# A change to a kernel

A Trainium2 kernel in raw Bass. Each change is traced through the code before it is run; then its result is given, and at the end why.

## The inputs

From the reference program:

~~~python
D_MODEL = 1024
BATCH = 1
SEQ = 128
DEPTH = 2
DEC_BATCH = 1
DEC_SEQ = 512
PAST_LEN = 128
GRID_W = 64
HEAD_DIM = 64
N_Q_HEADS = 8
N_KV_HEADS = 2
Q_PER_KV = N_Q_HEADS // N_KV_HEADS
ATTN_W = N_Q_HEADS * HEAD_DIM
KV_W = N_KV_HEADS * HEAD_DIM
WINDOW = 128
BLOCK = 128
ATTN_SCALE = 0.125
ROPE_THETA = 10000.0
NEG = -1e30
RWKV_HEADS = 4
RWKV_W = RWKV_HEADS * HEAD_DIM
DECAY_RANK = 64
ICLR_RANK = 64
GATE_RANK = 128
SHIFT_WIDTH = 3
DECAY_SCALE = 0.6065306597126334
GN_EPS = 64e-5
RWKV_IN_W = 3 * RWKV_W + GATE_RANK + 2 * DECAY_RANK + 2 * ICLR_RANK
RWKV_SPLITS = (RWKV_W, 2 * RWKV_W, 3 * RWKV_W, 3 * RWKV_W + GATE_RANK,
               3 * RWKV_W + GATE_RANK + 2 * DECAY_RANK)
FNET_GROUPS = 4
FNET_W = FNET_GROUPS * HEAD_DIM
MIX_W = ATTN_W + RWKV_W + FNET_W
IN_W = ATTN_W + 2 * KV_W + RWKV_IN_W + FNET_W
IN_SPLITS = (ATTN_W, ATTN_W + KV_W, ATTN_W + 2 * KV_W, ATTN_W + 2 * KV_W + RWKV_IN_W)
D_FF = -(-8 * D_MODEL // (3 * 256)) * 256
RMS_EPS = 1e-6
~~~

The reference program's inputs, by name, type and shape:

~~~text
x_prompt: float32 [1, 128, 1024]
x_sample: float32 [1, 512, 1024]
cache_k: float32 [1, 2, 128, 2, 64]
cache_v: float32 [1, 2, 128, 2, 64]
state_rwkv: float32 [1, 2, 2, 4, 64, 64]
c: float32 [1, 1024]
c_ctx: float32 [1024]
w_ada: float32 [2, 1024, 6144]
b_ada: float32 [2, 6144]
norm_mix_g: float32 [2, 1024]
norm_ffn_g: float32 [2, 1024]
w_in: float32 [2, 1024, 2176]
w_out: float32 [2, 1024, 1024]
attn_sink: float32 [2, 8]
rwkv_shift_w: float32 [2, 3, 1152]
rwkv_w0: float32 [2, 2, 256]
rwkv_w_up: float32 [2, 2, 64, 256]
rwkv_a0: float32 [2, 2, 256]
rwkv_a_up: float32 [2, 2, 64, 256]
rwkv_g_up: float32 [2, 128, 256]
rwkv_k_k: float32 [2, 256]
rwkv_k_a: float32 [2, 256]
rwkv_r_k: float32 [2, 4, 64]
rwkv_ln_g: float32 [2, 256]
rwkv_ln_b: float32 [2, 256]
ffn_w_in: float32 [2, 1024, 5632]
ffn_w_out: float32 [2, 2816, 1024]
norm_final_g: float32 [1024]
~~~

## The kernel

This version passes the check below. Parts that the changes do not touch are left out, as marked.

~~~python
import math
import numpy as np
import concourse.bass as bass
from concourse import mybir
from contextlib import ExitStack
D = 1024
NC_ = 128
NL = 512
T = NL + NC_
DEPTH = 2
KT = D // 128
DFF = 2816
# ... lines 13 to 70 left out
ADA_BLOCK = (0, 2, 1, 3) + tuple(range(4, 12))
NH = NL // 2
# ... lines 73 to 137 left out
GROUPS = latent_groups(0) + [[(0, 0, 0, 4), (2, 1, 0, 4), (1, 0, 1, 4), (3, 1, 1, 4)]] + latent_groups(1)
NPAIR = sum(len(g) for g in GROUPS)
def chain_steps(group):
    per_chain = {}
    for p, ht, d, t in group:
# ... lines 143 to 158 left out
    for g, group in enumerate(GROUPS):
        for p, ht, d, t in group:
            if g in (0, CTX_GROUP, 3):
                cur[(ht, d)] = (0, None)
        for (p, ht, d, t, hf, ck) in chain_steps(group):
# ... lines 164 to 176 left out
    def __init__(self, sem, per_layer, primed=0):
        self.sem, self.per, self.made, self.primed = sem, per_layer, 0, primed
# ... lines 179 to 181 left out
    def upto(self, l, n):
        assert l * self.per + n + self.primed > 0
        return l * self.per + n + self.primed
# ... lines 185 to 190 left out
        self.eng, self.sem, self.n = eng, sem, 0
# ... lines 192 to 195 left out
def build(nc, I, O):
# ... lines 197 to 201 left out
    MUL, ADD, SUB, MAX = ALU.mult, ALU.add, ALU.subtract, ALU.max
    ctx = ExitStack()
    with ctx:
        def sb(name, shape):
            return ctx.enter_context(nc.sbuf_tensor(name, shape, f32))
        signals = {}
        def sig(name, per, primed=0):
            s = Signal(ctx.enter_context(nc.semaphore(name)), per, primed)
            signals[name] = s
            return s
        def sem(name):
            return ctx.enter_context(nc.semaphore(name))
        x = sb("x", [128, KT, T])
        ring = sb("ring", [128, SLOTS, SLOT_W])
        def over(name, shape, dt):
            with nc.sbuf_tensor(name, shape, dt) as t_:
# ... lines 218 to 225 left out
        masks = sb("masks", [128, 2, 256])
# ... lines 227 to 260 left out
        with nc.sbuf_tensor("h", [128, KT, T], f32) as h, nc.sbuf_tensor("mix", [128, 25736], f32) as mix:
            pass
        def sbr(name, shape):
            return ctx.enter_context(nc.sbuf_tensor(name, shape, f32r))
        with ExitStack() as part:
            def sbp(name, shape):
                return part.enter_context(nc.sbuf_tensor(name, shape, f32r))
# ... lines 268 to 288 left out
        def mixv(at, n):
            return mix[:, at:at + n]
        def rows(at, n):
            return mix[:, at:at + n * T].rearrange("p (a t) -> p a t", t=T)
# ... lines 293 to 300 left out
        raw = mix[:, E0:E0 + 1286].rearrange("p (a t) -> p a t", t=643)
# ... lines 302 to 304 left out
        PB = 16006
        PW = 2272
        pb = [PB + PW * p for p in range(4)]
        KK1 = mixv(25736 - T, T)
        assert pb[3] + 2176 <= 25736 - T
        TOK = [mix[:, b:b + 512].rearrange("p (a t) -> p a t", a=4) for b in pb]
        def heads(at):
# ... lines 312 to 322 stand in the diff
        NT, N2T, N4I = pure_and_unit(1792), pure_and_unit(512), heads(2048)
        LP = [mix[:, b + 768:b + 1280].rearrange("p (h a t) -> p h a t", h=2, a=4) for b in pb]
# ... lines 325 to 336 stand in the diff
        cx_table = mixv(24714, 256)
        chan_table, cos_table = dft_rows[:, 0:512], dft_rows[:, 512:512 + 2 * (NH + 1)]
        sin_table = dft_rows[:, 1026:1026 + 2 * (NH - 1)]
        turned_in = mix[:, 24200:24200 + 2 * NH].rearrange("p (a t) -> p a t", a=2)
        RAW_W = 516
        Pm = mix[:, PB:PB + 6 * RAW_W].rearrange("p (m g t) -> p m g t", m=3, g=2)
        PT = mix[:, PB + 6 * RAW_W:PB + 6 * RAW_W + 4096].rearrange("p (m c g t) -> p m c g t", m=4, c=4, g=2)
        dg = mix[:, PB + 6 * RAW_W + 4096:PB + 6 * RAW_W + 4608].rearrange("p (m g t) -> p m g t", m=2, g=2)
# ... lines 345 to 356 left out
        xin = mix[:, 0:5 * D].rearrange("p (a t) -> p a t", a=5)
        crow = mix[0:16, 5 * D:5 * D + 128]
        xo = mix[:, 3840:3840 + 5 * D].rearrange("p (a t) -> p a t", a=5)
        grow = mix[:, 3840 + 5 * D:3840 + 6 * D]
        PS = ctx.enter_context(nc.psum_tensor("PS", [128, 8, 512], f32))
        ps = [PS[:, i, :] for i in range(8)]
# ... lines 363 to 423 left out
        ctx_zero = sig("ctx_zero", 1)
        n2 = NPAIR
        s0_ps = sig("s0_ps", 4, primed=1)
# ... lines 427 to 434 stand in the diff
        st_ps, st_sb = sig("st_ps", nstep), sig("st_sb", nstep)
        y_ps, y_sb = sig("y_ps", n2), sig("y_sb", n2)
        fin_ps, fin_sb, fin_st = sig("fin_ps", 1), sig("fin_sb", 1), sig("fin_st", 128)
# ... lines 438 to 456 left out
        ld_grow, xo_ps, xo_sb, rcol_ps, rcol_sb = (sem(x_) for x_ in ("ld_grow", "xo_ps", "xo_sb", "rcol_ps", "rcol_sb"))
# ... lines 458 to 474 left out
        def unit_weights(l, u):
# ... lines 476 to 480 left out
            elif u == NPROJ:
                parts = [rows_[:, 0:2, :].rearrange("p a t -> p (a t)")[:, 0:nk * 128].rearrange("p (k c) -> p k c", k=nk)
                         for rows_ in (row_lo[:, 13:15, :], in_lo[:, 4:6, :])]
            else:
                if u < NPROJ:
                    flat = (win0, win1)[u % 2].rearrange("p i c -> p (i c)")
                elif u == FFN0 + 2:
                    flat = wsplit
                elif u < FFN0 + 2 * NPLAIN:
# ... lines 490 to 494 left out
        def fast_slot(si, q):
            part = part_of(si)
            n = 7 * (si - FAST[part]) + q
            at = (n if part == 0 else n - 2) % 5
            if at < 3:
                both_ = [wsplit[:, 2048 - 1024 * at + 512 * i:2560 - 1024 * at + 512 * i].rearrange(
                    "p (k c) -> p k c", k=4) for i in range(2)]
            else:
                both_ = [(h_hi, h_lo)[at - 3][:, 0:4, TH + 128 * i:TH + 128 * i + 128] for i in range(2)]
# ... lines 504 to 512 left out
        def fast_in(q):
            first, second, left, right = slice(0, 4), slice(4, 8), slice(0, TH), slice(TH, T)
            own_, k, c = {A11: (0, first, left), A12: (0, second, left), S2_: (1, second, right), S1_: (1, first, left),
                          S3_: (1, first, right), S4_: (0, second, right), A22: (1, second, left)}[q]
            hi, lo = ((h_hi, h_lo), (T_hi, T_lo))[own_]
# ... lines 518 to 520 left out
        def params(e, l):
            e.wait_ge(par_ready.sem, par_ready.upto(l, 0))
            def prm(at, n, src):
                e.dma_start(prow[at:at + n, :], src.rearrange("(a p) -> a p", p=128)).then_inc(ld_prow[l], 16)
# ... lines 525 to 539 left out
        def _(e):
# ... lines 541 to 567 left out
            for n, (l, kind, i) in enumerate(CHUNKS):
# ... lines 569 to 601 left out
                elif kind in ("k", "v", "fn"):
                    c0 = {"k": 512, "v": 640, "fn": 1920 + 128 * i}[kind]
                    e.dma_start(dst[:, :, 0:128], src(I["w_in"], c0, 128)).then_inc(done, 16)
                elif kind == "wo":
# ... lines 606 to 613 left out
                elif kind == "f1":
# ... lines 615 to 631 left out
        def _(e):
# ... lines 633 to 641 left out
            for l in range(DEPTH):
# ... lines 643 to 648 left out
                if l == 0:
                    e.dma_start(masks[:, :, :], I["t_masks"]).then_inc(ld_tab, 16)
# ... lines 651 to 684 left out
                def by_r_and_rate(t):
                    e.wait_ge(exps_ready.sem, exps_ready.upto(l, t + 1))
                    taken(e, l, ("kinv", t))
                    rb = ush[:, t:t + 1, :].to_broadcast([128, 2, T])
                    kb = rate[t].unsqueeze(1).to_broadcast([128, 2, T])
                    H, A_, R_, K_, B_ = row_of[t]
                    nc.gpsimd.tensor_tensor(H[:, R_:R_ + 2, :], H[:, R_:R_ + 2, :], rb, MUL)
# ... lines 692 to 701 stand in the diff
                state_in(1)
                for g in range(1, 4):
                    unit_diagonals(g)
# ... lines 705 to 727 left out
        def _(e):
# ... lines 729 to 747 left out
            def spread(lat, cx, v):
                for at, n, c in ((0, QW, 0), (QW, QW, 1), (2 * QW, QW, 2), (3 * QW, NL - 3 * QW, 3), (NL, NC_, 3)):
                    w = mats[:, 5 + c, :]
                    out = cx[:, at - NL:at - NL + n] if at >= NL else lat[:, at:at + n]
                    last = mm(out, w, v[:, at - QW * c:at - QW * c + n], start=True, stop=True)
                return last
            for l in range(DEPTH):
# ... lines 755 to 782 left out
                def last_part(k):
# ... lines 784 to 787 left out
                    if k in PAIR_ENDS or k >= KT - 2:
                        for at, c0, step in ((0, 0, 128), (128, NL, 0)):
                            for c in range(4):
                                last = mm(ps[5][32 * c:32 * c + 32, at:at + 128], onesD[:, 0:32],
                                          sq[:, k % 2, c0 + step * c:c0 + step * c + 128],
                                          start=(k == 1 and at == 0), stop=(k == KT - 1), skip_group_check=True)
# ... lines 794 to 820 left out
                def ada_cols(j, la):
                    e.wait_ge(mrow_sb.sem, mrow_sb.upto(la, j + 1))
                    bank, at = (ps[4], 8 * ADA_BLOCK[j]) if j < 4 else (ps[5], 8 * j)
# ... lines 824 to 1028 left out
                def attention(first, last_pair, items_before):
                    for q_ in range(2):
                        e.wait_ge(acc_free[q_].sem, acc_free[q_].upto(l, (items_before + 1 - q_) // 2))
                    def scores(m):
# ... lines 1033 to 1035 left out
                        at = 0
                        for kind, t, nt in key_runs(b):
                            w = 128 * nt
                            for g in range(2):
                                r = slice(64 * g, 64 * g + 64)
                                src = kcT[r, :] if kind == "cache" else kt[r, 128 * t:128 * t + w]
                                last = mm(ps[2 * (m % 2) + g][:, at:at + w], qt[r, j, 128 * b:128 * b + 128], src,
                                          start=True, stop=True)
                            at += w
# ... lines 1045 to 1056 left out
                    def values(m):
# ... lines 1058 to 1063 left out
                        for c, (kind, t) in enumerate(tiles):
# ... lines 1065 to 1091 left out
                def recurrence(first, last_group, items_before, pairs_before):
# ... lines 1093 to 1096 left out
                    def products(g, n):
                        p, ht, d, t = GROUPS[g][n]
                        H, A_, R_, K_, B_ = row_of[ht]
                        e.wait_ge(tok_sb.sem, tok_sb.upto(l, 4 * g + n + 1))
# ... lines 1101 to 1112 stand in the diff
                        if g in (0, 3) and p == 3:
                            e.wait_ge(s0_sb.sem, s0_sb.upto(l, 2 * ht + 2))
                        if g == 3 and p == 3:
                            e.wait_ge(fin_sb.sem, fin_sb.upto(l, 1))
                        c = slice(128 * t, 128 * t + 128)
                        b0, b1 = ps[2 * p], ps[2 * p + 1]
                        tr(b0[:, 256:384], H[:, A_ + d, c], ident)
                        tr(b0[:, 384:512], H[:, K_ + d, c], ident)
                        tr(b1[:, 256:384], H[:, B_ + d, c], ident)
# ... lines 1122 to 1134 stand in the diff
                    for g in range(first, last_group):
                        group = GROUPS[g]
                        ng = len(group)
                        base = ng * g
                        for ht in sorted({q[1] for q in group}):
                            e.wait_ge(scaled_ready.sem, scaled_ready.upto(l, ht + 1))
                            e.wait_ge(ar_done.sem, ar_done.upto(l, ht + 1))
                        if g > first:
                            e.wait_ge(st_sb.sem, st_sb.upto(l, nchain[0]))
                            e.wait_ge(y_sb.sem, y_sb.upto(l, base))
# ... lines 1145 to 1150 left out
                        if g in (0, 3):
                            state_in(group[0][1])
                        for n in range(ahead_, ng):
# ... lines 1154 to 1160 left out
                        for n in range(1, ng):
                            squares(g, n)
                        gx = 6 * base
                        def copied(rnd, n):
                            e.wait_ge(left_sb.sem, left_sb.upto(l, gx + (rnd - 1) * ng + n + 1))
                        twos = [[(n, group[n][0], n % 2) for n in two_] for two_ in ((0, 1), (2, 3))]
                        def sides(there, i):
                            hd, ck, cs, os = halves[i]
                            return hd, (os if there else cs), cs, slice(64 * hd, 64 * hd + 64)
                        for two_ in twos:
                            for n, p, there in two_:
                                copied(1, n)
                            for i in range(4):
                                for n, p, there in two_:
                                    hd, far, own_, c = sides(there, i)
                                    last = mm(ps[2 * p + 1][far, c], D2T[p][own_, hd, :], D2[p][own_, 0, hd, :],
                                              start=True, stop=True)
                                    if i == 3:
                                        last.then_inc(right_ps(), 1)
                            for n, p, there in two_:
                                e.wait_ge(diag_sb.sem, diag_sb.upto(l, base + n + 1))
                            for i in range(4):
                                for n, p, there in two_:
                                    hd, far, own_, c = sides(there, i)
                                    last = mm(ps[2 * p][far, c], D2[p][own_, 1, hd, :], E1D[p][own_, hd, :],
# ... lines 1186 to 1188 left out
                        for two_ in twos:
                            for n, p, there in two_:
                                copied(2, n)
# ... lines 1192 to 1201 stand in the diff
                                    last = mm(ps[2 * p][own_, c], LP[p][own_, hd, KA, :], TOK[p][own_, tV, c],
                                              start=True, stop=True)
                                    if i == 3:
                                        last.then_inc(left_ps(), 1)
                        for two_ in twos:
                            for n, p, there in two_:
                                copied(3, n)
                            for i in range(4):
                                for n, p, there in two_:
                                    hd, far, own_, c = sides(there, i)
                                    last = mm(ps[2 * p + 1][far, c], FAR[p][own_, hd, :], Y_[p][own_, hd, :],
                                              start=True, stop=True)
                                    if i == 3:
                                        last.then_inc(right_ps(), 1)
                            for i in range(4):
                                for n, p, there in two_:
                                    hd, far, own_, c = sides(there, i)
                                    last = mm(ps[2 * p][far, 192 * hd:192 * hd + 192], Y_[p][own_, hd, :],
                                              a_w1_and_far(p, own_, hd), start=True, stop=True)
                                    if i == 3:
                                        last.then_inc(left_ps(), 1)
                        for two_ in twos:
                            for n, p, there in two_:
                                copied(4, n)
                            for i in range(4):
                                for n, p, there in two_:
                                    hd, far, own_, c = sides(there, i)
                                    last = mm(ps[2 * p + 1][own_, c], NN[p][far, hd, :], NT[p][far, 0, hd, :],
                                              start=True, stop=True)
                                    if i == 3:
                                        last.then_inc(right_ps(), 1)
                            for i in range(4):
                                for n, p, there in two_:
                                    hd, far, own_, c = sides(there, i)
                                    mm(ps[2 * p][own_, 192 * hd + 128:192 * hd + 192], NT[p][far, 0, hd, :],
                                       NN[p][far, hd, :], start=True, stop=True)
                            for i in range(4):
                                for n, p, there in two_:
                                    hd, far, own_, c = sides(there, i)
                                    last = mm(ps[2 * p][own_, 192 * hd:192 * hd + 128], NT[p][far, 1, hd, :],
                                              VV[p][far, hd, :], start=True, stop=True)
                                    if i == 3:
                                        last.then_inc(left_ps(), 1)
                        for two_ in twos:
                            for n, p, there in two_:
                                copied(5, n)
                            for i in range(4):
                                for n, p, there in two_:
                                    hd, far, own_, c = sides(there, i)
                                    last = mm(ps[2 * p + 1][far, c], NN[p][own_, hd, :], N2T[p][own_, 0, hd, :],
                                              start=True, stop=True)
                                    if i == 3:
                                        last.then_inc(right_ps(), 1)
                            for i in range(4):
                                for n, p, there in two_:
                                    hd, far, own_, c = sides(there, i)
                                    last = mm(ps[2 * p][far, 192 * hd:192 * hd + 128], N2T[p][own_, 1, hd, :],
                                              VV[p][own_, hd, :], start=True, stop=True)
                                    if i == 3:
                                        last.then_inc(left_ps(), 1)
                        for two_ in twos:
                            for n, p, there in two_:
                                copied(6, n)
                            for i in range(4):
                                for n, p, there in two_:
                                    hd, far, own_, c = sides(there, i)
                                    last = mm(ps[2 * p][own_, 128 * hd:128 * hd + 128], N4I[p][far, hd, :],
                                              VV[p][far, hd, :], start=True, stop=True)
                                    if i == 3:
# ... lines 1271 to 1276 stand in the diff
                                mm(b[o, 0:128], UG[p][r, hd, 0, :], b_and_br(p, r, hd), start=True, stop=True)
                            for o, hd, b, r, ho in quads:
                                mm(b[o, 128:192], TOK[p][r, tK, ho], TOK[p][r, tV, ho], start=True, stop=False)
                            for o, hd, b, r, ho in quads:
                                mm(b[o, 128:192], TOK[p][r, tB, ho], UG[p][r, hd, 1, :], start=False, stop=True)
                            for o, hd, b, r, ho in quads:
                                mm(b[o, 192:256], TOK[p][r, tV, ho], LP[p][r, hd, KR, :], start=True, stop=False,
                                   skip_group_check=True)
                            for o, hd, b, r, ho in quads:
                                last = mm(b[o, 192:256], UG[p][r, hd, 1, :], LP[p][r, hd, BR, :], start=False,
# ... lines 1287 to 1289 left out
                        order = y_order(group)
                        for i, (p, ht, d, t, hf, ck) in enumerate(chain_steps(group)):
                            n = [q[0] for q in group].index(p)
                            e.wait_ge(qmn_sb.sem, qmn_sb.upto(l, base + n + 1))
# ... lines 1294 to 1296 left out
                            elif need is None:
# ... lines 1298 to 1312 left out
                            if g in (0, 3) and i in (4, 5):
                                n = i - 4
                                assert GROUPS[g + 1][n][0] == order[n][0]
                                e.wait_ge(y_sb.sem, y_sb.upto(l, base + n + 1))
# ... lines 1317 to 1321 left out
                    e.wait_ge(y_sb.sem, y_sb.upto(l, len(GROUPS[0]) * last_group))
                recurrence(0, CTX_GROUP, ITEM_AT[("out", 0)], NATT_A)
                attention(NATT_A, NATT, ITEM_AT[("out", 0)])
                recurrence(CTX_GROUP, len(GROUPS), ITEM_AT[("out", 0)], NATT)
# ... lines 1326 to 1402 left out
        def _(e):
# ... lines 1404 to 1431 left out
            for l in range(DEPTH):
# ... lines 1433 to 1518 left out
                def lora_sigmoid(kind, t):
                    for d in range(2):
                        free, lat, cx = ready((kind, t, d))
                        at = (PR_W0 if kind == "w" else PR_A0) + 2 * d + t
# ... lines 1523 to 1543 left out
                def prep_exp(t, part):
# ... lines 1545 to 1549 left out
                    elif part == 1:
# ... lines 1551 to 1609 left out
                def recurrence(first, last_group):
                    for g in range(first, last_group):
                        group = GROUPS[g]
                        ng = len(group)
                        base = ng * g
# ... lines 1615 to 1618 left out
                        for d in range(2) if g in (0, 3) else ():
                            ht = group[0][1]
                            e.wait_ge(s0_ps.sem, s0_ps.upto(l, 2 * ht + 2))
                            ck = 0 if d == 0 else LCH - 1
                            act(St[ht][:, d, 0, :], ps[7][:, 64 * d:64 * d + 64], ACT.Copy,
                                scale=emid[:, ht, d, ck:ck + 1]).then_inc(s0_sb(), 1)
                        def tokens(n):
                            p = group[n][0]
# ... lines 1627 to 1639 stand in the diff
                            else:
                                act(VV[p], got[:, :, 0:128], ACT.Copy).then_inc(left_sb(), 1)
                        for n in range(ng):
                            tokens(n)
                        if g == 3:
                            row_split(ROW_EARLY[0])
                            row_split(ROW_EARLY[1])
                        if g == 4:
# ... lines 1648 to 1654 stand in the diff
                            e.wait_ge(ug_ps.sem, ug_ps.upto(l, base + n + 1))
                            act(UG[p].rearrange("p h a t -> p (h a t)"), ps[2 * p][:, 0:256],
                                ACT.Copy).then_inc(ug_sb(), 1)
# ... lines 1658 to 1665 left out
                recurrence(CTX_GROUP, len(GROUPS))
# ... lines 1667 to 1681 left out
                for k in range(KT):
                    if k + 2 < KT:
                        weight_high(NPROJ + k + 2)
                    elif k == KT - 1:
# ... lines 1686 to 1699 left out
                for k in range(KT):
                    e.wait_ge(hl_ready.sem, hl_ready.upto(l, KT + k + 1))
                    for s, (a, b) in enumerate(STREAMS):
# ... lines 1703 to 1715 left out
                def block_high(si, q):
# ... lines 1717 to 1720 left out
                    elif part == 0 and n > 0:
                        e.wait_ge(acc_ready.sem, acc_ready.upto(l, ITEM_AT[("gate" if n < 3 else "up", 1)] + 1))
                    elif part > 0 and n < 2:
                        e.wait_ge(sp_done.sem, sp_done.upto(l, 7 * si))
                    elif part > 0:
# ... lines 1726 to 1732 left out
                def block_ahead(si, q, step):
                    n = 7 * si + q + step
# ... lines 1735 to 1809 left out
        def _(e):
# ... lines 1811 to 1877 left out
            for l in range(DEPTH):
# ... lines 1879 to 1934 left out
                def prep(t, step):
# ... lines 1936 to 1938 left out
                    H, A_, R_, K_, B_ = row_of[t]
# ... lines 1940 to 1984 left out
                    elif step == 12:
                        V.tensor_tensor(H[:, A_:A_ + 2, :], H[:, A_:A_ + 2, :],
                                        rate[t].unsqueeze(1).to_broadcast([128, 2, T]), MUL).then_inc(ar_done(), 1)
# ... lines 1988 to 1999 left out
                for step in ("forward", "backward", 1, 2, 3, 4):
                    prep(0, step)
# ... lines 2002 to 2007 left out
                for step in range(5, 11):
                    prep(0, step)
                def attention(first, last_pair, between):
                    def softmax_in(m):
# ... lines 2012 to 2017 left out
                        V.tensor_copy(Pm[:, m % 3, :, 0:1], nsink[:, j:8:4].unsqueeze(2))
# ... lines 2019 to 2022 left out
                    def inverse(m):
# ... lines 2024 to 2028 left out
                        V.tensor_tensor(dg[:, m % 2, :, :], ident.unsqueeze(1).to_broadcast([128, 2, 128]),
                                        den[:, b % 2, j, :].unsqueeze(2).to_broadcast([128, 2, 128]),
# ... lines 2031 to 2039 left out
                    for m in range(first, last_pair + 3):
# ... lines 2041 to 2046 left out
                        if m - first in between:
                            kind, step = between[m - first]
                            kind(step)
# ... lines 2050 to 2053 left out
                own.after(V.tensor_tensor(mod[:, 16:48, :], ps[5][:, 32:96].rearrange("p (m s) -> p m s", s=2),
                                          par[:, PR_ADA + 16:PR_ADA + 48].unsqueeze(2).to_broadcast([128, 32, 2]), ADD))
                gains(l, 1)
                def second(step):
                    prep(1, step)
# ... lines 2059 to 2072 left out
                def recurrence(first, last_group):
                    for g in range(first, last_group):
                        group = GROUPS[g]
                        ng = len(group)
                        base = ng * g
# ... lines 2078 to 2114 stand in the diff
                            if g < CTX_GROUP:
                                prep(1, 7 + 2 * g)
                            elif g == 3:
                                row_lower(ROW_EARLY[0])
                            elif g == 4:
# ... lines 2120 to 2124 left out
                        elif g == 3:
                            row_lower(ROW_EARLY[1])
                        elif g == 4:
                            row_lower(ROW_EARLY[3])
                            row_lower(ROW_EARLY[4])
                        for n, (p, ht, d, t) in enumerate(group):
                            e.wait_ge(qmn_ps.sem, qmn_ps.upto(l, base + n + 1))
                            c = slice(128 * t, 128 * t + 128)
                            two = PS[:, 2 * p:2 * p + 2, :]
                            V.tensor_tensor(MN[:, p, 0, :, :], two[:, :, 0:64],
                                            eye64[:, :].unsqueeze(1).to_broadcast([128, 2, 64]), ADD)
                            V.tensor_tensor(Qt[p], two[:, :, 64:128],
                                            row_of[ht][0][:, 2 + d, c].rearrange("p (c t) -> p c t", c=2), ADD)
                            V.tensor_tensor(MN[:, p, 1, :, :], two[:, :, 128:192],
                                            dec[:, ht, d, 2 * t:2 * t + 2].unsqueeze(2).to_broadcast([128, 2, 64]),
                                            MUL).then_inc(qmn_sb(), 1)
                        order = y_order(group)
                        steps = chain_steps(group)
                        nseen = 0
                        for i, (p, ht, d, t, hf, ck) in enumerate(steps):
                            if needs_state(ck, d):
                                slot, need = PLAN[(ht, g, d, ck)]
                                e.wait_ge(st_ps.sem, st_ps.upto(l, nchain[0] + 1))
                                e.wait_ge(qmn_sb.sem, qmn_sb.upto(l, base + len(group)))
# ... lines 2149 to 2156 left out
                            e.wait_ge(y_ps.sem, y_ps.upto(l, base + n + 1))
                            c = slice(128 * t, 128 * t + 128)
                            yc = ush[:, 2 + ht, c].rearrange("p (c t) -> p c t", c=2)
                            yp = PS[:, 2 * p:2 * p + 2, 192:256]
                            if first_touch(g, d, t):
                                V.tensor_copy(yc, yp).then_inc(y_sb(), 1)
                            else:
                                e.wait_ge(y_sb.sem, y_sb.upto(l, base + n))
                                V.tensor_tensor(yc, yc, yp, ADD).then_inc(y_sb(), 1)
                        if g == CTX_GROUP - 1:
                            e.wait_ge(y_ps.sem, y_ps.upto(l, base + len(group)))
                            V.memset(St[0][:, :, 0, :], 0.0)
                            V.memset(St[1][:, :, 0, :], 0.0).then_inc(ctx_zero(), 1)
                        if g == len(GROUPS) - 1:
# ... lines 2171 to 2173 left out
                recurrence(CTX_GROUP, len(GROUPS))
# ... lines 2175 to 2349 left out
def tables():
# ... lines 2351 to 2360 left out
        mats[32 * c, 5 + c, 0:HD] = 1.0
        mats[32 * c + 16, 5 + c, HD:128] = 1.0
    out["t_mats"] = mats
# ... lines 2364 to 2375 stand in the diff
    am = np.zeros((128, 5, 128), np.float32)
    am[:, 1] = np.where(t >= i, 0.0, -1e30)
    am[:, 3] = np.where(t <= i, 0.0, -1e30)
# ... lines 2379 to 2393 left out
    q, at = np.arange(1, NH + 1), np.arange(NH + 1)
    a = 2 * np.pi * (np.outer(q, at) % NL) / NL
# ... lines 2396 to 2407 left out
def kernel(**inputs):
# ... lines 2409 to 2412 left out
    arrays, I, O = {}, {}, {}
# ... lines 2414 to 2416 left out
        I[name] = nc.dram_tensor("in_" + name, a.shape, f32, kind="ExternalInput").ap()
    for name, shape in OUTS:
        O[name] = nc.dram_tensor("out_" + name, shape, f32, kind="ExternalOutput").ap()
    build(nc, I, O)
    r = _run(nc, [arrays], core_ids=[0])
    return tuple(r.results[0]["out_" + name] for name, _ in OUTS)
~~~

## The check

Each version is built for the chip and then run in the instruction-level simulator with its race detector on. The run must end, and the outputs must be finite and agree with the reference within bounds. A version can fail by a data race, a semaphore race, a deadlock, NaN or inf, wrong values, a read of memory that it has not written, or a refusal by the build. The simulator fills memory that was never written with NaN and refuses most reads of bytes that still belong to an earlier tile.

## Change 1, to the kernel above

~~~diff
--- before.py
+++ after.py
@@ -312,11 +312,10 @@
             return [mix[:, b + at:b + at + 128].rearrange("p (h t) -> p h t", h=2) for b in pb]
         def pure_and_unit(at):
             return [mix[:, b + at:b + at + 256].rearrange("p (a h t) -> p a h t", a=2, h=2) for b in pb]
-        FAR_NEAR = [mix[:, b + 1280:b + 2560].rearrange("p (a s) -> p a s", a=2)[:, :, 0:128].rearrange(
-            "p a (h t) -> p a h t", h=2) for b in pb]
-        FAR, D1 = heads(1280), heads(1920)
-        E1D, D2T, D4I, W_, Y_ = heads(512), heads(640), heads(1920), heads(1536), heads(1664)
-        W1 = heads(640)
+        NEAR = pure_and_unit(1920)
+        FAR, DT, D1 = heads(1280), heads(1920), heads(2048)
+        W1_AND_Y = [mix[:, b + 640:b + 640 + 2048].rearrange("p (a s) -> p a s", a=2)[:, :, 0:128] for b in pb]
+        E1D, D2T, D4I, W_, Y_ = heads(512), heads(640), heads(2048), heads(1536), heads(1664)
         D2 = pure_and_unit(1408)
         NV = [mix[:, b + 1280:b + 1664].rearrange("p (h s) -> p h s", h=2) for b in pb]
         VV, NN = [v[:, :, 0:128] for v in NV], [v[:, :, 128:192] for v in NV]
@@ -325,12 +324,12 @@
         UG = [mix[:, b + 1536:b + 1792].rearrange("p (h a t) -> p h a t", h=2, a=2) for b in pb]
         Qt = [mix[:, b + 1792:b + 1920].rearrange("p (c t) -> p c t", c=2) for b in pb]
         tA, tK, tB, tV = range(4)
-        KA, KR, BA, BR = range(4)
+        KA, KR, BR = range(3)
         def a_w1_and_far(p, r, hd):
             at = pb[p] + 64 * hd
             return mix[r, at:at + 1920].rearrange("p (a t) -> p a t", t=640)[:, :, 0:64]
         def b_and_br(p, r, hd):
-            at, step = pb[p] + 256 + 64 * hd, 704 + 192 * hd
+            at, step = pb[p] + 256 + 64 * hd, 640 + 192 * hd
             return mix[r, at:at + 2 * step].rearrange("p (a t) -> p a t", t=step)[:, :, 0:64]
         rope = mix[:, PB:PB + 1024].rearrange("p (a t) -> p a t", a=2)
         Z = mix[:, PB:PB + 1536].rearrange("p (a t) -> p a t", a=3)
@@ -427,8 +426,9 @@
         s0_sb = sig("s0_sb", 4)
         tok_ps, tok_sb = sig("tok_ps", n2), sig("tok_sb", n2)
         prod_ps, lp_sb, diag_sb, near_sb = (sig(x_, n2) for x_ in ("prod_ps", "lp_sb", "diag_sb", "near_sb"))
+        far_sb, raw_sb, out_sb = (sig(x_, n2) for x_ in ("far_sb", "raw_sb", "out_sb"))
         left_ps, left_sb = sig("left_ps", 6 * n2), sig("left_sb", 6 * n2)
-        right_ps, right_sb = sig("right_ps", 6 * n2), sig("right_sb", 6 * n2)
+        right_ps, right_sb = sig("right_ps", 5 * n2), sig("right_sb", 5 * n2)
         ug_ps, ug_sb = sig("ug_ps", n2), sig("ug_sb", n2)
         qmn_ps, qmn_sb = sig("qmn_ps", n2), sig("qmn_sb", n2)
         nstep = sum(1 for g in GROUPS for s in chain_steps(g) if needs_state(s[5], s[2]))
@@ -692,10 +692,19 @@
                     nc.gpsimd.tensor_tensor(H[:, A_:A_ + 2, :], H[:, A_:A_ + 2, :], kb, MUL).then_inc(ar_done(), 1)
                 def unit_diagonals(g):
                     for n, (p, ht, d, t) in enumerate(GROUPS[g]):
-                        e.wait_ge(lp_sb.sem, lp_sb.upto(l, 4 * g + n + 1))
-                        nc.gpsimd.tensor_tensor(E1D[p], LP[p][:, :, BA, :],
+                        e.wait_ge(near_sb.sem, near_sb.upto(l, 4 * g + n + 1))
+                        nc.gpsimd.tensor_tensor(E1D[p], DT[p],
                                                 eye64[:, :].unsqueeze(1).to_broadcast([128, 2, 64]), ADD).then_inc(
                                                     diag_sb(), 1)
+                    for n, (p, ht, d, t) in enumerate(GROUPS[g]):
+                        e.wait_ge(raw_sb.sem, raw_sb.upto(l, 4 * g + n + 1))
+                        nc.gpsimd.tensor_tensor(LP[p][:, :, KA, :], LP[p][:, :, KA, :],
+                                                masks[:, d, 0:64].unsqueeze(1).to_broadcast([128, 2, 64]),
+                                                MUL).then_inc(lp_sb(), 1)
+                    for n, (p, ht, d, t) in enumerate(GROUPS[g]):
+                        out_ = LP[p][:, :, KR:BR + 1, :].rearrange("p h a t -> p h (a t)")
+                        nc.gpsimd.tensor_tensor(out_, out_, masks[:, d, 64:192].unsqueeze(1).to_broadcast([128, 2, 128]),
+                                                MUL).then_inc(out_sb(), 1)
                 state_in(0)
                 by_r_and_rate(0)
                 unit_diagonals(0)
@@ -1101,12 +1110,14 @@
                         tiles = [(hd, rows_of[hd], rows_of[ck], rows_of[1 - ck],
                                   slice(128 * t + 64 * ck, 128 * t + 64 * ck + 64)) for ck in range(2) for hd in range(2)]
                         for hd, hs, cs, os, c in tiles:
-                            mm(ps[2 * p + hd][cs, 128:256], H[hs, B_ + d, c], H[hs, d:d + 3:2, c], start=True, stop=True)
+                            mm(ps[2 * p + hd][cs, 128:256], H[hs, B_ + d, c], by_r_and_a(H, hs, d, c), start=True, stop=True)
                         for hd, hs, cs, os, c in tiles:
                             mm(ps[2 * p + hd][cs, 256:320], H[hs, A_ + d, c], H[hs, B_ + d, c], start=True, stop=True)
                         for hd, hs, cs, os, c in tiles:
                             last = mm(ps[2 * p + hd][cs, 0:128], H[hs, K_ + d, c], H[hs, d:d + 3:2, c], start=True, stop=True)
                         last.then_inc(prod_ps(), 1)
+                    def by_r_and_a(H, hs, d, c):
+                        return H[hs, 0:4, c].rearrange("p (a d) t -> p a d t", a=2)[:, ::-1, d, :]
                     def token_tiles(g, n):
                         p, ht, d, t = GROUPS[g][n]
                         H, A_, R_, K_, B_ = row_of[ht]
@@ -1122,13 +1133,13 @@
                         tr(b1[:, 384:512], ush[:, 4 + ht, c], ident).then_inc(tok_ps(), 1)
                     def squares(g, n):
                         p = GROUPS[g][n][0]
-                        e.wait_ge(near_sb.sem, near_sb.upto(l, 4 * g + n + 1))
+                        e.wait_ge(raw_sb.sem, raw_sb.upto(l, 4 * g + n + 1))
                         for hd, ck, cs, os in halves:
-                            last = mm(ps[2 * p + 1][cs, 64 * hd:64 * hd + 64], LP[p][cs, hd, BA, :], D1[p][cs, hd, :],
+                            last = mm(ps[2 * p + 1][cs, 64 * hd:64 * hd + 64], DT[p][cs, hd, :], D1[p][cs, hd, :],
                                       start=True, stop=True)
                         last.then_inc(right_ps(), 1)
                         for hd, ck, cs, os in halves:
-                            last = mm(ps[2 * p][cs, 64 * hd:64 * hd + 64], D1[p][cs, hd, :], LP[p][cs, hd, BA, :],
+                            last = mm(ps[2 * p][cs, 64 * hd:64 * hd + 64], D1[p][cs, hd, :], DT[p][cs, hd, :],
                                       start=True, stop=True)
                         last.then_inc(left_ps(), 1)
                     ahead_ = 0
@@ -1192,10 +1203,10 @@
                             for i in range(4):
                                 for n, p, there in two_:
                                     hd, far, own_, c = sides(there, i)
-                                    last = mm(ps[2 * p + 1][own_, c], D4I[p][far, hd, :], W_[p][far, hd, :],
-                                              start=True, stop=True)
-                                    if i == 3:
-                                        last.then_inc(right_ps(), 1)
+                                    mm(ps[2 * p + 1][own_, c], D4I[p][far, hd, :], W_[p][far, hd, :],
+                                       start=True, stop=True)
+                            for n, p, there in two_:
+                                e.wait_ge(lp_sb.sem, lp_sb.upto(l, base + n + 1))
                             for i in range(4):
                                 for n, p, there in two_:
                                     hd, far, own_, c = sides(there, i)
@@ -1271,6 +1282,7 @@
                                         last.then_inc(ug_ps(), 1)
                         for n, (p, ht, d, t) in enumerate(group):
                             e.wait_ge(ug_sb.sem, ug_sb.upto(l, base + n + 1))
+                            e.wait_ge(out_sb.sem, out_sb.upto(l, base + n + 1))
                             quads = [(rows_of[hd], hd, ps[2 * p + ck], rows_of[ck], slice(64 * hd, 64 * hd + 64))
                                      for hd in range(2) for ck in range(2)]
                             for o, hd, b, r, ho in quads:
@@ -1627,13 +1639,22 @@
                             e.wait_ge(tok_ps.sem, tok_ps.upto(l, base + n + 1))
                             act(TOK[p].rearrange("p (b a) t -> p b (a t)", b=2), PS[:, 2 * p:2 * p + 2, 256:512],
                                 ACT.Copy).then_inc(tok_sb(), 1)
+                        def keys_copy(n):
+                            p = group[n][0]
+                            e.wait_ge(far_sb.sem, far_sb.upto(l, base + n + 1))
+                            act(LP[p][:, :, 0:3, :].rearrange("p h a t -> p h (a t)"), PS[:, 2 * p:2 * p + 2, 0:192],
+                                ACT.Copy).then_inc(raw_sb(), 1)
                         def left_copy(rnd, n):
                             p = group[n][0]
                             e.wait_ge(left_ps.sem, left_ps.upto(l, 6 * base + (rnd - 1) * ng + n + 1))
-                            e.wait_ge(right_sb.sem, right_sb.upto(l, 6 * base + (rnd - 1) * ng + n + 1))
+                            if rnd != 3:
+                                e.wait_ge(right_sb.sem, right_sb.upto(
+                                    l, 5 * base + (0, 1, None, 2, 3, 4)[rnd - 1] * ng + n + 1))
                             got = ps[2 * p][:, 0:384].rearrange("p (h s) -> p h s", h=2)
-                            if rnd <= 3:
-                                act((D2T, W_, W1)[rnd - 1][p], ps[2 * p][:, 0:128].rearrange("p (h t) -> p h t", h=2),
+                            if rnd == 3:
+                                act(W1_AND_Y[p], PS[:, 2 * p:2 * p + 2, 0:128], ACT.Copy).then_inc(left_sb(), 1)
+                            elif rnd < 3:
+                                act((D2T, W_)[rnd - 1][p], ps[2 * p][:, 0:128].rearrange("p (h t) -> p h t", h=2),
                                     ACT.Copy).then_inc(left_sb(), 1)
                             elif rnd <= 5:
                                 act(NV[p], got, ACT.Copy).then_inc(left_sb(), 1)
@@ -1648,7 +1669,12 @@
                             e.wait_ge(ft_done.sem, ft_done.upto(l, 2))
                             row_split(ROW_EARLY[4])
                             row_split(ROW_EARLY[5])
-                        for rnd in range(1, 7):
+                        keys_copy(0)
+                        for n in range(1, ng):
+                            keys_copy(n)
+                            left_copy(1, n - 1)
+                        left_copy(1, ng - 1)
+                        for rnd in range(2, 7):
                             for n in range(ng):
                                 left_copy(rnd, n)
                         for n, (p, ht, d, t) in enumerate(group):
@@ -2078,37 +2104,42 @@
                         if g == 0:
                             prep(1, 5)
                             prep(1, 6)
+                        def far_part(n):
+                            p, ht, d, t = group[n]
+                            V.tensor_tensor(FAR[p], PS[:, 2 * p:2 * p + 2, 256:320],
+                                            masks[:, d, 192:256].unsqueeze(1).to_broadcast([128, 2, 64]),
+                                            MUL).then_inc(far_sb(), 1)
                         def factors(n):
                             p, ht, d, t = group[n]
                             e.wait_ge(prod_ps.sem, prod_ps.upto(l, base + n + 1))
                             two = PS[:, 2 * p:2 * p + 2, :]
-                            V.tensor_tensor(LP[p].rearrange("p h a t -> p h (a t)"), two[:, :, 0:256],
-                                            masks[:, d, :].unsqueeze(1).to_broadcast([128, 2, 256]),
-                                            MUL).then_inc(lp_sb(), 1)
-                            V.tensor_tensor(FAR_NEAR[p], two[:, :, 256:320].unsqueeze(1).to_broadcast([128, 2, 2, 64]),
+                            V.tensor_tensor(NEAR[p], two[:, :, 192:320].rearrange("p h (a t) -> p a h t", a=2),
                                             near[:, d, 0:2, :].unsqueeze(2).to_broadcast([128, 2, 2, 64]),
                                             MUL).then_inc(near_sb(), 1)
                         def right_copy(rnd, n):
                             p = group[n][0]
-                            e.wait_ge(right_ps.sem, right_ps.upto(l, 6 * base + (rnd - 1) * ng + n + 1))
+                            e.wait_ge(right_ps.sem, right_ps.upto(l, 5 * base + (0, 1, None, 2, 3, 4)[rnd - 1] * ng + n + 1))
                             got = ps[2 * p + 1][:, 0:128].rearrange("p (h t) -> p h t", h=2)
                             if rnd in (1, 4, 5):
                                 V.tensor_tensor({1: D2, 4: NT, 5: N2T}[rnd][p],
                                                 got.unsqueeze(1).to_broadcast([128, 2, 2, 64]),
                                                 near[:, 0, 2:4, :].unsqueeze(2).to_broadcast([128, 2, 2, 64]),
                                                 ADD).then_inc(right_sb(), 1)
-                            elif rnd in (2, 6):
+                            else:
                                 V.tensor_tensor((D4I if rnd == 2 else N4I)[p], got,
                                                 eye64[:, :].unsqueeze(1).to_broadcast([128, 2, 64]),
                                                 ADD).then_inc(right_sb(), 1)
-                            else:
-                                V.tensor_copy(Y_[p], got).then_inc(right_sb(), 1)
                         for n in range(ng):
                             factors(n)
-                        for rnd in range(1, 7):
+                            far_part(n)
+                        for n in range(ng):
+                            right_copy(1, n)
+                        for n in range(ng):
+                            right_copy(2, n)
+                        for rnd in range(4, 7):
                             for n in range(ng):
                                 right_copy(rnd, n)
-                            if rnd != 3:
+                            if rnd != 4:
                                 continue
                             if g == CTX_GROUP:
                                 mirror(0)
@@ -2364,12 +2395,12 @@
     i, t = p[:, None] % CH, np.arange(CH)[None, :]
     same = (i // SUB_CH) == (t // SUB_CH)
     m = np.zeros((128, 2, 4, CH), np.float32)
-    m[:, 0, 0], m[:, 0, 1], m[:, 0, 2], m[:, 0, 3] = i < t, i <= t, same & (i < t), i <= t
-    m[:, 1, 0], m[:, 1, 1], m[:, 1, 2], m[:, 1, 3] = i > t, i >= t, same & (i > t), i >= t
+    m[:, 0, 0], m[:, 0, 1], m[:, 0, 2], m[:, 0, 3] = i < t, i <= t, i <= t, ~same & (i > t)
+    m[:, 1, 0], m[:, 1, 1], m[:, 1, 2], m[:, 1, 3] = i > t, i >= t, i >= t, ~same & (i < t)
     out["t_masks"] = m.reshape(128, 2, 4 * CH)
     nf = np.zeros((128, 2, 4, CH), np.float32)
-    nf[:, 0, 0], nf[:, 0, 1] = ~same & (i > t), same & (i > t)
-    nf[:, 1, 0], nf[:, 1, 1] = ~same & (i < t), same & (i < t)
+    nf[:, 0, 0], nf[:, 0, 1] = same & (i < t), same & (i > t)
+    nf[:, 1, 0], nf[:, 1, 1] = same & (i > t), same & (i < t)
     nf[:, :, 3] = (i == t)[:, None, :]
     out["t_near"] = nf
     i, t = p[:, None], p[None, :]
~~~

### Trace

1. Hunks in order.
- Views: `NEAR` at b+1920..2176, its halves `DT` (1920) and `D1` (2048); `FAR` 1280; `D4I` moves to 2048; `W1_AND_Y` covers 640..768 and 1664..1792.
- `BR` becomes 2, `BA` goes, and the `b_and_br` step falls to 640+192hd.
- Semaphores `far_sb`, `raw_sb`, `out_sb` are added; `right_*` drops to 5 per item.
- GpSimd: `E1D` from `DT`, then in-place masks on KA and on KR/BR.
- PE: B products in order R, A; `squares` waits `raw_sb`; the Y product loses its increment; waits on `lp_sb` and `out_sb` appear.
- ACT: `keys_copy`, a joint round 3 copy, new order of round 1.
- DVE: `far_part`, a smaller `factors`, no round 3.
- Tables: `t_masks`, `t_near`.

2. Do the offsets agree? LP sits at b+768 with 256 per head. BR is at 768+128+256hd = 896+256hd, and B of TOK at 256+64hd; the difference is 640+192hd, the new step. `a_w1_and_far` reads 0, 640, 1280: A, W1, FAR. `W1_AND_Y` has stride 1024: 640 and 1664, which are W1 and `Y_`. Its enclosing slice for p=3 ends at 22822+2688 = 25510, below 25736. `NEAR` ends at 22822+2176 = 24998, below KK1 at 25096. Offsets agree.

3. Do columns and masks match? Bank 2p+hd holds K·A at 0:64, K·R at 64:128, B·R at 128:192, B·A at 192:256, A·B at 256:320. `keys_copy` moves 0:192 into slots KA, KR, BR. `NEAR` takes 192:320, so DT is B·A under `same & (i < t)` and D1 is A·B under `same & (i > t)`, for d=0; d=1 is mirrored. `FAR` uses `masks[..., 192:256]`, now `~same & (i > t)`. Mask columns 0:64 are strict for KA, and 64:192 inclusive for KR and BR. The values are the former ones.

4. Is `by_r_and_a` sound? Rows 0:4 split as (a d) give A rows 0,1 and R rows 2,3; `Qt` adds row 2+d, which confirms R. `[:, ::-1, d, :]` starts at row 2+d and steps back 2T = 1280 elements. Partitions still come from dim 0. The step fits a 16-bit `step_elem` as the Trainium skill's SBUF page describes it, if signed; that page's measured list includes a one-row backward step for VectorE. Whether the builder slices with a negative step is not printed. This remains a small residual risk.

5. Other operands. `NEAR` has one PSUM input, three free dims on each side, like the old `FAR_NEAR`. In `unit_diagonals` GpSimd touches only LP, DT, E1D, `masks`, `eye64`, all SBUF. ACT's [128,2,192] and [128,2,128] reads have matching outputs. All legal.

6. Does GpSimd read `masks` after the load? Its read follows `raw_sb`, which follows `far_sb`, whose producer on DVE itself reads `masks`, as `factors` did. DVE's own load wait is left out but served the old read.

7. PSUM hand-off at the start, item n, banks 2p and 2p+1. DVE runs near, then far, and `far_sb` fires on far. ACT waits `far_sb` and reads both banks, then `raw_sb`. PE `squares` waits `raw_sb` and only then writes. ACT and DVE never meet in a bank here. Is D1 complete for PE though only far is tied to the chain? Near precedes far on the strict FIFO VectorE queue; far's completion carries it.

8. Right counts. Squares give index 0, the `copied(1)` block 1, `copied(3)` 2, `copied(4)` 3, `copied(5)` 4. The tuple (0,1,None,2,3,4) maps rounds 1,2,4,5,6 to these. With g=0, ng=4: round 4 item 0 waits 5·0+8+1 = 9; PE has made 8 in the first two rounds. For g=4, base=16, round 6 item 3 waits 80+16+4 = 100 = 5·NPAIR. Left counts stay 6 per item. They agree.

9. Round 3 without the right increment: Y matmuls go to bank 2p+1, then K·V to bank 2p with `left_ps`. The Trainium skill states matmuls complete in program order, so Y is complete when ACT reads both banks. PE's write to 2p+1 follows `copied(2)`, and `left_copy(2)` waited right index 1, so DVE's D4I read is over. In `copied(3)` PE writes both banks only after the joint copy.

10. SBUF reuse. D4I overwrites D1 after right index 1, and all squares precede that on PE. NT at 1792..2048 overwrites DT; GpSimd reads DT for `E1D`, but PE waited `diag_sb` in round 2, before right index 2. W1 overwrites D2T, last read in round 2. `Y_` at 1664 lies past D2's end. FAR at 1280..1408 survives until NV, and NV waits left round 4, after FAR's reads. N2T overwrites E1D and W1 after their last reads.

11. Next group. Near of g+1 needs `prod_ps`, issued after the chain of g has begun, so rounds 5, 6 and the QMN reads of LP are done. Could GpSimd's `out_` of g be unfinished when ACT rewrites LP? PE waited `out_sb` for each item before QMN, which closes it, and closes the attention reuse of the same mix area too.

12. Deadlock? ACT: tokens 0..3, keys 0, keys 1, left(1,0), and so on. left(1,0) needs right_copy(1,0), which stands behind `far_part(3)` on DVE, hence products(3) on PE. Inside `products` the only wait is `tok_sb`. Squares(0) now needs ACT past tokens(3); the PE lines 1154 to 1160 that place squares(0) are left out, but `for n in range(ahead_, ng):` stands ahead of them, filling the items not run ahead. GpSimd waits near for 0..3, then raw for 0..3; raw(3) needs no `lp_sb` or `diag_sb`, since squares read DT and D1. PE's `lp_sb` wait comes after all squares. No cycle in the printed lines. For g=3 and g=4 ACT's `row_split` now precedes `raw_sb`; its producers are left out, though ACT already had to pass it before `left_copy(1)`.

13. Masked values: KA is read by PE only after `lp_sb`, KR and BR only after `out_sb`. Each of the three new semaphores, and `lp_sb`, has one printed producing engine.

14. Weighing: no fault was met. The riskiest new access is ACT's read of Y in bank 2p+1 without its own increment, closed by in-order matmul completion before `left_ps`. The reversed slice and the unprinted squares(0) placement leave some doubt. The forecast is a pass.

Verdict before the run: it passes the check (chance of passing: 83 in 100).

### Result

The version passed the check. It also gave the right result on a Trainium2 chip.

## Why change 1 passed

A near version failed with a data race:

~~~text
PsumBankConflict: PSUM bank conflict (core 0): Activation READ(PS) and the earlier DVE READ(PS) both use PSUM bank 0, partitions 0-31, and nothing orders them: the earlier instruction is DVE instruction #231 and engine Activation is only synchronized with DVE instructions through #229.
Prior Instruction I-21709 : DVE TensorTensor out=[dt.float32@mix_set+16774:[[25736, 128], [256, 2], [1, 192]]] in=[dt.float32@PS_set:[[4096, 128], [512, 2], [1, 192]], dt.float32@masks_set:[[512, 128], [0, 2], [1, 192]]] op=AluOpType.mult  update:S[lp_sb]++1
[cut]
~~~

From that version to this one (the hunks that bear on the fault; 3 others are left out):

~~~diff
--- before.py
+++ after.py
@@ -427,5 +427,5 @@
         tok_ps, tok_sb = sig("tok_ps", n2), sig("tok_sb", n2)
         prod_ps, lp_sb, diag_sb, near_sb = (sig(x_, n2) for x_ in ("prod_ps", "lp_sb", "diag_sb", "near_sb"))
-        far_sb = sig("far_sb", n2)
+        far_sb, raw_sb, out_sb = (sig(x_, n2) for x_ in ("far_sb", "raw_sb", "out_sb"))
         left_ps, left_sb = sig("left_ps", 6 * n2), sig("left_sb", 6 * n2)
         right_ps, right_sb = sig("right_ps", 5 * n2), sig("right_sb", 5 * n2)
@@ -1125,5 +1134,5 @@
                     def squares(g, n):
                         p = GROUPS[g][n][0]
-                        e.wait_ge(near_sb.sem, near_sb.upto(l, 4 * g + n + 1))
+                        e.wait_ge(raw_sb.sem, raw_sb.upto(l, 4 * g + n + 1))
                         for hd, ck, cs, os in halves:
                             last = mm(ps[2 * p + 1][cs, 64 * hd:64 * hd + 64], DT[p][cs, hd, :], D1[p][cs, hd, :],
@@ -1631,4 +1640,9 @@
                             act(TOK[p].rearrange("p (b a) t -> p b (a t)", b=2), PS[:, 2 * p:2 * p + 2, 256:512],
                                 ACT.Copy).then_inc(tok_sb(), 1)
+                        def keys_copy(n):
+                            p = group[n][0]
+                            e.wait_ge(far_sb.sem, far_sb.upto(l, base + n + 1))
+                            act(LP[p][:, :, 0:3, :].rearrange("p h a t -> p h (a t)"), PS[:, 2 * p:2 * p + 2, 0:192],
+                                ACT.Copy).then_inc(raw_sb(), 1)
                         def left_copy(rnd, n):
                             p = group[n][0]
@@ -1656,5 +1670,10 @@
                             row_split(ROW_EARLY[4])
                             row_split(ROW_EARLY[5])
-                        for rnd in range(1, 7):
+                        keys_copy(0)
+                        for n in range(1, ng):
+                            keys_copy(n)
+                            left_copy(1, n - 1)
+                        left_copy(1, ng - 1)
+                        for rnd in range(2, 7):
                             for n in range(ng):
                                 left_copy(rnd, n)
@@ -2086,4 +2105,9 @@
                             prep(1, 5)
                             prep(1, 6)
+                        def far_part(n):
+                            p, ht, d, t = group[n]
+                            V.tensor_tensor(FAR[p], PS[:, 2 * p:2 * p + 2, 256:320],
+                                            masks[:, d, 192:256].unsqueeze(1).to_broadcast([128, 2, 64]),
+                                            MUL).then_inc(far_sb(), 1)
                         def factors(n):
                             p, ht, d, t = group[n]
@@ -2093,15 +2117,4 @@
                                             near[:, d, 0:2, :].unsqueeze(2).to_broadcast([128, 2, 2, 64]),
                                             MUL).then_inc(near_sb(), 1)
-                        def by_keys(n):
-                            p, ht, d, t = group[n]
-                            V.tensor_tensor(LP[p][:, :, 0:3, :].rearrange("p h a t -> p h (a t)"),
-                                            PS[:, 2 * p:2 * p + 2, 0:192],
-                                            masks[:, d, 0:192].unsqueeze(1).to_broadcast([128, 2, 192]),
-                                            MUL).then_inc(lp_sb(), 1)
-                        def far_part(n):
-                            p, ht, d, t = group[n]
-                            V.tensor_tensor(FAR[p], PS[:, 2 * p:2 * p + 2, 256:320],
-                                            masks[:, d, 192:256].unsqueeze(1).to_broadcast([128, 2, 64]),
-                                            MUL).then_inc(far_sb(), 1)
                         def right_copy(rnd, n):
                             p = group[n][0]
@@ -2119,14 +2132,9 @@
                         for n in range(ng):
                             factors(n)
+                            far_part(n)
                         for n in range(ng):
                             right_copy(1, n)
-                            if n % 2 == 1:
-                                by_keys(n // 2)
                         for n in range(ng):
                             right_copy(2, n)
-                            if n % 2 == 1:
-                                by_keys(2 + n // 2)
-                        for n in range(ng):
-                            far_part(n)
                         for rnd in range(4, 7):
                             for n in range(ng):
~~~

The delicate place is the first use of banks `2 * p` and `2 * p + 1` after the products. In the near version DVE ran `by_keys(0)` after `right_copy(1, 0)` and `right_copy(1, 1)`. ACT's `left_copy` waits only for `left_ps` and `right_sb`, and neither follows `by_keys(0)`. The message shows DVE #231, a read of `[1, 192]` that updates `lp_sb`, while ACT is synchronized only through #229. The width, `lp_sb` and the output at 16774 = 16006 + 768, the start of `LP[0]`, make #231 the `by_keys` of pair 0. By the printed order #229 is likely `right_copy(1, 0)`, and the ACT read `left_copy(1, 0)`. The rule is in the message, and the Trainium skill's PSUM page gives it for the chip: two engines' reads of one bank and quadrant must be ordered.

Here DVE's last read of the products is `far_part(n)`. ACT makes the 192-column read itself in `keys_copy`, behind `e.wait_ge(far_sb.sem, far_sb.upto(l, base + n + 1))`. `squares` waits for `raw_sb`, so DVE's next read of those banks, `right_copy(1, n)`, comes after ACT's read. The masking of KA, KR and BR moved to GpSimd, which works only in SBUF; the near and far masks stay on DVE.

By the printed code the near version's `squares`, gated by `near_sb`, also wrote columns 0 to 127 before `by_keys` read them. The `raw_sb` wait prevents that too; the resulting values were not run.

The trace in hindsight. The forecast was right. Step 7 decided it: near, far, `far_sb`, ACT copy, `raw_sb`, `squares` is the chain that the near version lacked. Recounts agree: 896+256hd for BR, 25510 and 24998 as ends, 9 for the first round 4 wait, 100 for the last. Step 14 ranked the joint read of Y as riskiest, while the near failure lay in the hand-off of step 7. Step 12 rested on the left-out placement of squares(0), and step 11 partly on left-out chain lines. The result settles the deadlock doubt and the builder's acceptance of the reversed slice. Step 7 leans on the strict FIFO queue and far's completion, not on the drain, which the Trainium skill's VectorE page says is no visibility fence; the chip run was right but proves no general order.

To carry over. When a PSUM read moves later or to another engine, check for each bank that every other engine's next access, reads included, is ordered after that read, by its own wait or through a chain of waits. Check also that the matmul reusing those columns waits for it.
